# A change to a kernel

A Trainium2 kernel in raw Bass. Each change is traced through the code before it is run; then its result is given, and at the end why.

## The inputs

From the reference program:

~~~python
D_MODEL = 1024
BATCH = 1
SEQ = 512
DEPTH = 1
CHUNK = 64
EPS = 1e-6
ATT_HEADS = 16
ATT_KV_HEADS = 2
HEAD_DIM = 64
ATT_GROUP = ATT_HEADS // ATT_KV_HEADS
ATT_WIDTH = ATT_HEADS * HEAD_DIM
KV_WIDTH = ATT_KV_HEADS * HEAD_DIM
WINDOW = 128
WINDOW_CHUNKS = WINDOW // CHUNK
KEY_BLOCK = (WINDOW_CHUNKS + 1) * CHUNK
ROPE_DIM = HEAD_DIM // 4
ROPE_THETA = 500000.0
SG_BLOCK = 128
SG_GROUPS = 8
SG_WIDTH = 1024
SG_GROUP_WIDTH = SG_WIDTH // SG_GROUPS
N_BRANCHES = 2
IN_SIZES = [ATT_WIDTH, KV_WIDTH, KV_WIDTH, ATT_WIDTH,
            SG_WIDTH, SG_WIDTH, SG_WIDTH,
            N_BRANCHES * D_MODEL]
IN_WIDTH = int(sum(IN_SIZES))
IN_SPLITS = [int(s) for s in np.cumsum(IN_SIZES)[:-1]]
N_META = 16
D_MIX = D_MODEL
D_POOL = D_MIX // 4
POOL_WINDOWS = (2, 4, 8, 16)
POOL_GROUPS = len(POOL_WINDOWS)
POOL_GW = D_POOL // POOL_GROUPS
D_CONV = D_MIX // 4
CONV_K = 31
D_RNN = D_MIX - D_POOL - D_CONV
RG_HEADS = 8
RG_HD = D_RNN // RG_HEADS
RG_CONV_K = 4
RG_C = 8.0
def setup_inputs(seed=0):
    out = dict(first_inputs(seed))
    for name, value in second_inputs(seed + 1).items():
        if name != "x":
            out[name + "_2"] = value
    return out
def setup_inputs(seed=0):
    import zlib
    import numpy as np
    out = dict(_drawn_inputs(seed))
    spreads = {}
    factors = {'b_merge': 23.925,
     'att_sinks': 48.332,
     'sg_ln_g': 8.0,
     'sg_ln_b': 40.453,
     'convb_dw_b_2': 5.869,
     'convb_ln_g_2': 3.67,
     'convb_ln_b_2': 8.0,
     'rg_b_a_2': 62.499,
     'rg_b_x_2': 42.084,
     'sg_b': 3.02}
    for name, (base, spread) in spreads.items():
        noise = np.random.default_rng([zlib.crc32(name.encode()), seed]).standard_normal(out[name].shape)
        drawn = base * np.exp(spread * noise) if base else spread * noise
        out[name] = __import__('jax').numpy.asarray(drawn.astype(out[name].dtype))
    for name, factor in factors.items():
        out[name] = (out[name] * factor).astype(out[name].dtype)
    return out
~~~

## The kernel

This version passes the check below. Parts that the changes do not touch are left out, as marked.

~~~python
import concourse.bass as bass
from concourse import mybir
from contextlib import ExitStack
F32 = mybir.dt.float32
R32 = mybir.dt.float32r
ALU = mybir.AluOpType
ACT = mybir.ActivationFunctionType
AX = mybir.AxisListType
D = 1024
S = 512
NM = 16
SM = S + NM
EPS = 1e-6
KINDS = ("_high", "_low", "_inverse", "_turned", "_products")
class Book:
    def __init__(self, new_sem):
        self.new_sem, self.sems, self.count, self.value = new_sem, {}, {}, {}
    def restart(self):
        self.count = dict.fromkeys(self.count, 0)
    def kind(self, name):
        return next(("all" + k for k in KINDS if name.endswith(k)), name)
    def done(self, name, key=None, by=1):
        kind = self.kind(name)
        if kind not in self.sems:
            self.sems[kind] = self.new_sem("s_" + kind)
        self.count[kind] = self.count.get(kind, 0) + by
        self.value[name, key] = self.count[kind]
        return self.sems[kind], by
class Waits:
    def __init__(self, engine, book):
        self.engine, self.book, self.passed = engine, book, {}
    def wait_ge(self, name, key=None):
        kind = self.book.kind(name)
        value = self.book.value[name, key] if key is not None else self.book.count[kind]
        if self.passed.get(kind, 0) < value:
            self.passed[kind] = value
            self.engine.wait_ge(self.book.sems[kind], value)
class CountOnly:
    def nothing(self, *a, **k):
        return self
# ... lines 41 to 44 left out
    def wait_ge(self, name, key=None):
        pass
def weight_blocks():
    blocks, tiles = [], []
    def cols(nm, r0, c0, n, kk=8, per=2):
# ... lines 50 to 79 left out
        tiles.extend((None, (i, n, h)) for n in range(7) for h in range(2))
    return blocks, tiles
J_Q, J_ZA, J_U, J_V, J_GATE, J_GS, J_SGO, J_WO = 2, 10, 18, 34, 42, 58, 66, 74
J_IN2, J_CG, J_OUT2, J_UP = 82, 92, 96, 104
GATE2, VALUE2, CX2, POOL2 = (82, 86), (83, 87), (84, 85, 88, 89), (90, 91)
ROTATING = (1, 2, 0, 3)
UP_BANKS = (4, 5, 0, 1, 2, 3, 4, 5), (6, 7, 0, 1, 2, 3, 4, 5)
MLP_ORDER = (4, 5, 6, 7, 0, 1, 2, 3)
SWAPPED = [8 + i if i < 8 else i - 8 if i < 16 else i for i in range(32)]
TAPS = 22
P11, P_7, P_5, P12, P_6, P_3, P_4 = range(7)
LOW_BY_DVE = ((P_7, 1), (P12, 1), (P_3, 1))
def build(nc, t):
    with ExitStack() as ctx:
        def sb(name, shape, dt=F32):
            return ctx.enter_context(nc.sbuf_tensor(name, shape, dt))
        b = Book(lambda name: ctx.enter_context(nc.semaphore(name)))
        Fm = sb("Fm", [128, 4, 4224])
        Hl = sb("Hl", [128, 8, 512], R32)
        Ah = sb("Ah", [128, 4224], R32)
        Al = sb("Al", [128, 4224], R32)
        raw = sb("raw", [128, 2, 8, 256])
        whi = sb("whi", [128, 3, 8, 128], R32)
        wlo = sb("wlo", [128, 3, 8, 128], R32)
        P = sb("P", [128, 2048])
# ... lines 105 to 111 left out
        with ExitStack() as first:
            Hh = first.enter_context(nc.sbuf_tensor("Hh", [128, 8, 512], R32))
            M = first.enter_context(nc.sbuf_tensor("M", [128, 5120], R32))
            Vt = first.enter_context(nc.sbuf_tensor("Vt", [128, 4, 2, 128], R32))
        X = sb("X", [128, 8, 512])
        w12_w22 = sb("w12_w22", [128, 3072])
        x_part = sb("x_part", [128, 2048], R32)
        x_sum_7 = sb("x_sum_7", [128, 1024])
        ps = ctx.enter_context(nc.psum_tensor("ps", [128, 8, 512], F32))
        def f(ap):
            return ap.bitcast(F32)
        F1, F2, F3, F4 = (Fm[:, i, 0:4096].rearrange("p (k n) -> p k n", k=8) for i in range(4))
        F1f, F2f, F3f, F4f = (Fm[:, i, 0:4096] for i in range(4))
        A8h = Ah[:, 0:4096].rearrange("p (k n) -> p k n", k=8)
        A8l = Al[:, 0:4096].rearrange("p (k n) -> p k n", k=8)
        AMh = Ah[:, :].rearrange("p (k n) -> p k n", k=8)
# ... lines 128 to 142 left out
        RB = Rb[:, 0:512]
# ... lines 144 to 161 left out
        def q_at(part):
            return qs[part].rearrange("p (j n e c) -> p j n e c", j=4, n=8, e=2)
# ... lines 164 to 199 left out
        cg = A14[:, 4264:6312].rearrange("p (c n) -> p c n", c=4)
        sgt = A14[:, 6312:7368].rearrange("p (c n) -> p c n", c=2)
        cv = A14[:, 7368:8392].rearrange("p (c n) -> p c n", c=2)
        B4 = Fm[:, 3, :]
        xc = B4[:, 0:2112].rearrange("p (c n) -> p c n", c=4)
        w_set = [[B4[:, 2112 + 528 * i:2640 + 528 * i] for i in range(3)],
                 [B4[:, 3696:4224], P[:, 0:528], P[:, 528:1056]]]
# ... lines 207 to 211 left out
        def at_cg(c):
            return ps[:, c, :] if c < 3 else cg[:, c]
        tmpf = tmp[:].rearrange("p i n -> p (i n)")
        ones_r, sums_h, sums_l = Ah[:, 4096:4224], x_part[:, 0:512], x_part[:, 512:1024]
        OT, Z = (F.rearrange("p (t c) -> p t c", t=4) for F in (F1f, F3f))
        Hl_flat = Hl[:].rearrange("p k n -> p (k n)")
        by4 = lambda ap: ap.rearrange("p (k n) -> p k n", k=4)
        by2 = lambda ap: ap.rearrange("p (k n) -> p k n", k=2)
# ... lines 220 to 226 left out
        acc = [by2(F4f[:, 1024 * i:1024 * i + 1024]) for i in range(4)]
        acc_of = {P11: 0, P_7: 1, P_5: 2, P_6: 3}
# ... lines 229 to 231 left out
        blocks, tiles = weight_blocks()
        n_tiles = len(tiles)
        def raw_block(blk):
            _, _, _, kk, per = blocks[blk]
            return raw[:, blk % 2].rearrange("p k n -> p (k n)")[:, 0:1024 * per].rearrange("p (k n) -> p k n", k=kk)
        def quarter(q, r, h):
            return by2(quarters[q, r][:, 1024 * h:1024 * h + 1024])
        def raw_tile(j):
            blk, i = tiles[j]
            if blk is None:
                _, n, h = i
                if n == P_7:
                    return w_sum3[h]
                return quarter(*{P11: (0, 0), P12: (1, 0), P_3: (1, 1)}.get(n, (0, 1)), h)
            n = 1024 // blocks[blk][3]
            return raw_block(blk)[:, :, n * i:n * i + n]
        def tile_rows(j):
            return 2 if tiles[j][0] is None else blocks[tiles[j][0]][3]
        def w_tile(w, j):
            return w[:, j % 3].rearrange("p k n -> p (k n)").rearrange("p (k n) -> p k n", k=tile_rows(j))
        def w_hi(j):
            return w_tile(whi, j)
        def w_lo(j):
            return w_tile(wlo, j)
        def low_ready(j):
            return ("w_low" if tiles[j][0] is None and tiles[j][1][1:] in LOW_BY_DVE else "lo"), j
        def last_tile(blk):
            return max(j for j in range(n_tiles) if tiles[j][0] == blk)
        def pair_banks(j):
            return (0, 1) if (j - J_IN2) % 2 == 0 else (2, 3)
        def up_tile(part, n):
            return J_UP + 22 * part + n
        def down_tile(part, n, h):
            return J_UP + 22 * part + 8 + 2 * n + h
        def down_bank(n, r):
            return 2 * (n % 4) + r
        def x_half(rows, features):
            return X[:, 4 * features:4 * features + 4, 256 * rows:256 * rows + 256]
        def x_operand(n):
            return {P11: x_half(0, 0), P_7: x_sum7, P12: x_half(0, 1), P_4: x_half(1, 1)}.get(n, x_sum)
        def x_slot(part, n):
            return x_parts[(7 * part + n) % 3]
        def y_half(rows, cols):
            return OT[:, 2 * rows:2 * rows + 2, 512 * cols:512 * cols + 512]
        def slot(u):
            return tmp[:, u % 7, 0:512]
        U_Q, U_ZA, U_PV, U_GATE, U_GS, U_SGO, U_META = 2, 10, 18, 34, 42, 50, 58
# ... lines 279 to 294 left out
                    w.wait_ge("lo", last_tile(blk - 2))
# ... lines 296 to 404 left out
        def tensor_program(e, w):
            def product(j, groups, xh, xl, x_ready, ks=range(8), free=(), start=True, stop=True, tail=0, between={}):
                w.wait_ge("hi", j)
                kk = blocks[tiles[j][0]][3]
                ks = list(ks)
                order = []
                for part in (ks[:len(ks) - tail], ks[len(ks) - tail:]):
                    order += [(k, w_hi, x) for k in part for x in (xh, xl)] + [(k, w_lo, xh) for k in part]
                for g, banks in enumerate(groups):
                    for ev in free[g:g + 1]:
                        w.wait_ge(*ev)
                    for n, (k, of, x) in enumerate(order):
                        if (g, n) in between:
                            between[g, n]()
                        w.wait_ge(*x_ready(k))
                        if of is w_lo:
                            w.wait_ge("lo", j)
                        for bk, c0, c1 in banks:
                            mm = e.matmul(ps[:, bk, 0:c1 - c0], of(j)[:, k % kk, 128 * g:128 * g + 128], x[:, k, c0:c1],
                                          start=(start and n == 0), stop=(stop and n == len(order) - 1))
                    mm.then_inc(*b.done("products", (j, g)))
# ... lines 426 to 735 left out
            def mlp_sums():
                w.wait_ge("mlp_ones", 0)
                w.wait_ge("mlp_sums_low", 0)
                for n, x in enumerate((sums_h, sums_l)):
                    mm = e.matmul(ps[:, 6, :], ones_r, x, start=(n == 0), stop=(n == 1))
                mm.then_inc(*b.done("mlp_row_sums", 0))
            def residual(n):
                bk = 7 - n % 2
                if n > 1:
                    w.wait_ge("residual_set", n - 2)
                elif n == 1:
                    w.wait_ge("mlp_mean", 0)
                w.wait_ge("x1_late", n)
                for i in range(4):
                    mm = e.transpose(ps[:, bk, 128 * i:128 * i + 128], F3[:, n, 128 * i:128 * i + 128], ident[:])
                mm.then_inc(*b.done("residual_turned", n))
            def down(part, n):
                xh, xl = x_slot(part, n)
                w.wait_ge("a_high", (part, n))
                for h in range(2):
                    j = down_tile(part, n, h)
                    w.wait_ge("hi", j)
                    ks = (2 * h, 2 * h + 1)
                    for low in range(2):
                        for r in range(2):
                            if h == 0 and low == 0:
                                w.wait_ge(*down_free(part, n, r))
                            for k, x in ([(k, xh) for k in ks] if low else [(k, x) for x in (xh, xl) for k in ks]):
                                if x is xl:
                                    w.wait_ge("a_low", (part, n))
                                if low:
                                    w.wait_ge(*low_ready(j))
                                of = w_lo if low else w_hi
                                mm = e.matmul(ps[:, down_bank(n, r), :], x[:, k, 128 * r:128 * r + 128], of(j)[:, k % 2],
                                              start=(h == 0 and low == 0 and k == 0 and x is xh), stop=(h == 1 and low == 1 and k == 3))
                            if low and (h or r):
                                mm.then_inc(*b.done("products", (j, r)))
            def down_free(part, n, r):
                if n >= 4:
                    return "down_out", (part, n - 4, r)
                if part == 0 and n == 3:
                    return "residual_set", 7
                return "drained", up_tile(part, (2, 4, 6, 0)[n] + r)
            for part in range(4):
                for n in range(8):
                    j = up_tile(part, n)
                    bk = UP_BANKS[min(part, 1)][n]
                    if part:
                        free = [("down_out", (part - 1, 3 + n // 2, n % 2))]
                    else:
                        free = [("drained", j - 6)] if n >= 6 else [("x1_late", bk)] if bk < 4 else [("conv_low", bk - 4)]
                    product(j, [[(bk, 0, 512)]], A8h, A8l, lambda k: ("u3_low", k), MLP_ORDER, free=free)
                    if part == 0 and n == 2:
                        mlp_sums()
                    if part == 0 and 3 <= n < 7:
# ... lines 791 to 794 left out
            xh, xl = x_slot(3, P_4)
            w.wait_ge("a_low", (3, P_4))
            order = [(k, w_hi, x) for k in range(4) for x in (xh, xl)] + [(k, w_lo, xh) for k in range(4)]
            for r, c0, c1, bk in ((0, 0, 512, 4), (1, 0, 256, 5), (1, 256, 512, 6)):
                if bk == 6:
                    w.wait_ge("down_out", (3, 3, 0))
                else:
                    w.wait_ge(*down_free(3, P_4, r))
                for m, (k, of, x) in enumerate(order):
                    j = down_tile(3, P_4, k // 2)
                    w.wait_ge("hi", j)
                    if of is w_lo:
                        w.wait_ge(*low_ready(j))
                    mm = e.matmul(ps[:, bk, 0:c1 - c0], x[:, k, 128 * r:128 * r + 128], of(j)[:, k % 2, c0:c1],
                                  start=(m == 0), stop=(m == 11))
                mm.then_inc(*b.done("last_products", (2 + r, c0 // 256)))
        def scalar_program(e, w):
            def copy(out, src, scale=1.0):
                return e.activation(out, src, ACT.Copy, scale=scale)
            def cast(j):
                blk, i = tiles[j]
                if blk is not None:
                    w.wait_ge(f"raw_in{blk % 2}", blk)
                else:
                    part, n, h = i
                    if n in (P11, P12, P_3):
                        w.wait_ge(f"quarter{int(n != P11)}{int(n == P_3)}_in", part)
                    else:
                        w.wait_ge({P_7: "w_sum7", P_5: "w_sum5", P_6: "w_sum6", P_4: "w_sum4"}[n], (part, h))
                if j >= 3:
                    w.wait_ge("products", (j - 3, 1 if tiles[j - 3][0] is None else {8: 0, 4: 1, 2: 3}[tile_rows(j - 3)]))
                copy(w_hi(j), raw_tile(j)).then_inc(*b.done("hi", j))
            def x_high(k):
                w.wait_ge("gn_set", 0)
                w.wait_ge("x_turned", k)
                copy(Hh[:, k], ps[:, 4 + k % 4, :], g_n[:, k:k + 1]).then_inc(*b.done("x_high", k))
            def first_high(i):
                w.wait_ge("first_in1", 0)
                copy(whi[:, i, 4:8], raw_block(0)[:, 4:8, 128 * i:128 * i + 128]).then_inc(*b.done("hi", i))
            def identity(key):
                copy(id_r, ident[:]).then_inc(*b.done("id_set", key))
# ... lines 836 to 1223 left out
            def residual(n):
                w.wait_ge("x1_late", 3)
                w.wait_ge("residual_turned", n)
                src = ps[:, 7 - n % 2, :].rearrange("p (t c) -> p t c", t=4)
                copy(OT[:, :, 128 * n:128 * n + 128], src).then_inc(*b.done("residual_set", n))
            def a_high(part, n):
                if n in (P11, P12, P_4):
                    w.wait_ge("act_set", (part, 3 if n == P11 else 7))
                else:
                    w.wait_ge("x_sum", (part, n))
                if (part, n) > (0, 2):
                    before = 7 * part + n - 3
                    w.wait_ge("products", (down_tile(before // 7, before % 7, 1), 1))
                else:
                    w.wait_ge("products", (J_UP - 1, 3))
                copy(x_slot(part, n)[0], x_operand(n)).then_inc(*b.done("a_high", (part, n)))
            cast(106)
            w.wait_ge("products", (J_UP - 1, 3))
            copy(ones_r, ones[:]).then_inc(*b.done("mlp_ones", 0))
            for n in range(4):
# ... lines 1244 to 1249 left out
            cast(108)
            w.wait_ge("mlp_inverse", 0)
            e.activation(RB, RB, ACT.Sqrt).then_inc(*b.done("mlp_factor", 0))
            for n in range(3, 7):
                cast(up_tile(0, n) + 2)
                residual(2 * n - 6)
                residual(2 * n - 5)
                if n > 4:
                    a_high(0, n - 5)
            cast(up_tile(0, 7) + 2)
            for part in range(4):
                if part:
                    for n in range(8):
                        cast(up_tile(part, n) + 2)
                        if n in (5, 6):
                            a_high(part, n - 5)
                for i in range(14):
                    if part < 3 or i < 12:
                        cast(down_tile(part, 0, i) + 2)
                    for n in {1: (P_5,), 2: (P12,), 4: (P_6,), 8: (P_3,), 9: (P_4,)}.get(i, ()):
                        a_high(part, n)
            def square(r, c0, n, o, total):
                return e.activation(F2f[:, o:o + n], OT[:, r, c0:c0 + n], ACT.Square, accum_out=total)
# ... lines 1273 to 1283 left out
            for r in range(4):
                w.wait_ge(*(("down_out", (3, P12, r)) if r < 2 else ("y22_set", 0)))
                square(r, 512 * (r // 2), 512, 512 * r, ssq[:, 2 * r:2 * r + 1]).then_inc(*b.done("first_square", r))
            for r in range(2):
# ... lines 1288 to 1297 left out
        def vector_program(e, w):
            def step():
                return b.done("vector_step")
            def low(out, src, high):
                return e.tensor_tensor(out, src, f(high), ALU.subtract)
            def scaled(out, bk, R, j):
                e.tensor_tensor(out, ps[:, bk, :], R, ALU.mult).then_inc(*b.done("drained", j))
# ... lines 1305 to 1642 left out
                e.tensor_tensor(F3[:, n], ps[:, ROTATING[n % 4], :], F4[:, n], ALU.add).then_inc(*b.done("drained", j))
# ... lines 1644 to 1687 left out
                e.tensor_tensor(half(out), ps[:, b0:b1 + 1, 0:264], half(Rb[:]), ALU.mult).then_inc(*b.done("drained", j))
# ... lines 1689 to 1762 left out
                e.tensor_tensor(at_cg(c), ps[:, c, :], Rb[:, 16:SM], ALU.mult).then_inc(*b.done("drained", j))
# ... lines 1764 to 1888 left out
                e.tensor_tensor(F3[:, m], ps[:, m % 4, :], F3[:, m], ALU.add).then_inc(*b.done("x1_late", m))
            def u3_low(m):
                w.wait_ge("u3_high", m)
                e.scalar_tensor_tensor(A8l[:, m], F3[:, m], g_u[:, m:m + 1], f(A8h[:, m]), ALU.mult,
                                       ALU.subtract).then_inc(*b.done("u3_low", m))
            for m in (4, 0):
                x1_late(m)
# ... lines 1896 to 1909 left out
            w.wait_ge("mlp_row_sums", 0)
            e.tensor_scalar(RB, ps[:, 6, :], 1.0 / D, EPS, ALU.mult, ALU.add).then_inc(*b.done("mlp_mean", 0))
            w.wait_ge("mlp_mean", 0)
            e.reciprocal(RB, RB).then_inc(*b.done("mlp_inverse", 0))
            def act(part, n):
                j, y = up_tile(part, n), X[:, n]
                if n == 0:
                    w.wait_ge(*(("a_low", (part - 1, P_4)) if part else ("products", (J_UP - 1, 3))))
                w.wait_ge("products", (j, 0))
                w.wait_ge("mlp_factor", 0)
                scaled(y, UP_BANKS[min(part, 1)][n], RB, j)
                w.wait_ge("drained", j)
                e.scalar_tensor_tensor(y, y, 0.0, y, ALU.max, ALU.mult).then_inc(*b.done("act_set", (part, n)))
            def x_sums(part, n):
                one, other, old = {P_7: (x_half(1, 0), x_half(0, 0), None), P_5: (x_half(1, 0), x_half(1, 1), None),
                                   P_6: (x_half(0, 0), x_sum, P_5), P_3: (x_half(0, 1), x_sum, P_6)}[n]
                w.wait_ge("act_set", (part, 3 if n == P_7 else 7))
                if old is not None:
                    w.wait_ge("a_low", (part, old))
                elif part:
                    w.wait_ge("a_low", (part - 1, P_3))
                e.tensor_tensor(x_operand(n), one, other, ALU.subtract).then_inc(*b.done("x_sum", (part, n)))
            def a_low(part, n):
                w.wait_ge("a_high", (part, n))
                low(x_slot(part, n)[1], x_operand(n), x_slot(part, n)[0]).then_inc(*b.done("a_low", (part, n)))
            def w_sum(part, n, h):
                out = w_sum3[h] if n == P_7 else quarter(0, 1, h)
                if n == P_7:
                    w.wait_ge("quarter01_in", part)
                    w.wait_ge("quarter11_in", part)
                    if part:
                        w.wait_ge(*low_ready(down_tile(part - 1, P_7, h)))
                elif n == P_5:
                    w.wait_ge("w_sum7", (part, h))
                    w.wait_ge("quarter00_in", part)
                else:
                    w.wait_ge("quarter10_in", part)
                    w.wait_ge(*low_ready(down_tile(part, P_5 if n == P_6 else P_6, h)))
                other = {P_7: (1, 1), P_5: (0, 0), P_6: (1, 1), P_4: (1, 0)}[n]
                name = {P_7: "w_sum7", P_5: "w_sum5", P_6: "w_sum6", P_4: "w_sum4"}[n]
                e.tensor_tensor(out, quarter(0, 1, h), quarter(*other, h), ALU.add).then_inc(*b.done(name, (part, h)))
            def w_low(part, n, h):
                j = down_tile(part, n, h)
                w.wait_ge("hi", j)
                low(w_lo(j), raw_tile(j), w_hi(j)).then_inc(*b.done("w_low", j))
            def add(y, x, op=ALU.add):
                e.tensor_tensor(y, y, x, op).then_inc(*step())
                w.wait_ge("vector_step")
            def out(part, n):
                for r in range(2):
                    bank = ps[:, down_bank(n, r), :]
                    y = (acc[acc_of[n]][:, r] if n in acc_of else
                         y_half(0, 0)[:, r] if n == P12 else y_half(0, 1)[:, r] if n == P_3 else y_half(1, 0)[:, r])
                    w.wait_ge("products", (down_tile(part, n, 1), r))
                    signal = b.done("down_out", (part, n, r))
                    if n in acc_of and part == 0:
                        e.tensor_copy(y, bank).then_inc(*signal)
                    else:
                        if n not in acc_of and part == 0:
                            w.wait_ge("residual_set", 7)
                        elif part:
                            w.wait_ge("down_out", (part - 1, n, r))
                        e.tensor_tensor(y, bank, y, ALU.add).then_inc(*signal)
            def last_out(n):
                for r in range(2):
                    bank = ps[:, down_bank(n, r), :]
                    w.wait_ge("products", (down_tile(3, n, 1), r))
                    signal = b.done("down_out", (3, n, r))
                    if n == P_6:
                        w.wait_ge("down_out", (3, P11, r))
                        e.tensor_tensor(acc[3][:, r], bank, acc[0][:, r], ALU.subtract).then_inc(*signal)
                        continue
                    if n in (P11, P12):
                        y, y2 = y_half(0, 0)[:, r], None
                    else:
                        y, y2 = y_half(1, 1)[:, r], y_half(1, 0)[:, r] if n == P_7 else y_half(0, 1)[:, r]
                    w.wait_ge("vector_step")
                    e.tensor_tensor(y, y, bank, ALU.add).then_inc(*(signal if n == P12 else step()))
                    if n == P11:
                        e.tensor_copy(acc[0][:, r], bank).then_inc(*signal)
                    elif n != P12:
                        e.tensor_tensor(y2, y2, bank, ALU.subtract if n == P_7 else ALU.add).then_inc(*signal)
            def spread_sums():
                add(acc[3], acc[0], ALU.subtract)
                add(y_half(0, 0), acc[0])
                add(acc[2], acc[3])
                add(y_half(0, 1), acc[2])
                add(y_half(1, 1), acc[2])
                add(y_half(1, 1), acc[1])
                add(y_half(1, 0), acc[1], ALU.subtract)
                add(y_half(1, 0), acc[3], ALU.subtract)
            for part in range(4):
                last = part == 3
                if part:
                    out(part - 1, P_4)
                for n in range(4):
                    act(part, n)
                x_sums(part, P_7)
                act(part, 4)
                a_low(part, P11)
                w_sum(part, P_7, 0)
                act(part, 5)
                a_low(part, P_7)
                w_sum(part, P_7, 1)
                act(part, 6)
                if last:
                    spread_sums()
                w_sum(part, P_5, 0)
                w_sum(part, P_5, 1)
                act(part, 7)
                x_sums(part, P_5)
                a_low(part, P_5)
                w_low(part, P_7, 1)
                last_out(P11) if last else out(part, P11)
                a_low(part, P12)
                x_sums(part, P_6)
                last_out(P_7) if last else out(part, P_7)
                w_sum(part, P_6, 0)
                w_sum(part, P_6, 1)
                a_low(part, P_6)
                w_low(part, P12, 1)
                last_out(P_5) if last else out(part, P_5)
                x_sums(part, P_3)
                last_out(P12) if last else out(part, P12)
                a_low(part, P_3)
                w_sum(part, P_4, 0)
                w_low(part, P_3, 1)
                if not last:
                    out(part, P_6)
                    w_sum(part, P_4, 1)
                    a_low(part, P_4)
                    out(part, P_3)
            w_sum(3, P_4, 1)
            last_out(P_6)
            a_low(3, P_4)
            def times_g(r, c0, n, name, key):
                e.tensor_tensor(Z[:, r, c0:c0 + n], OT[:, r, c0:c0 + n], gl[:, c0:c0 + n], ALU.mult).then_inc(
                    *b.done(name, key))
            def first_mean(r):
                w.wait_ge("first_square", r)
                e.tensor_scalar(v4[:, r:r + 1], ssq[:, 2 * r:2 * r + 1], 1.0 / D, EPS, ALU.mult, ALU.add).then_inc(
                    *b.done("first_mean", r))
            def last_add(r, i, bk, c0, n):
                y = OT[:, r, c0:c0 + n]
                w.wait_ge(*(("products", (down_tile(3, P_3, 1), r)) if r < 2 else ("last_products", (r, i))))
                e.tensor_tensor(y, ps[:, bk, 0:n], y, ALU.add).then_inc(*b.done("last_added", (r, i)))
                w.wait_ge("last_added", (r, i))
                times_g(r, c0, n, "last_times", r if (r, i) != (3, 0) else (r, i))
            def last_mean(r, i):
                so_far, mean = v4[:, r:r + 1], v4[:, 4 + r:5 + r]
                last = r < 3 or i == 1
                total = R3[:, 0:1] if i else ssq[:, 2 * r + 1:2 * r + 2]
                w.wait_ge("last_square", (r, i))
                w.wait_ge(*(("vector_step",) if i else ("first_mean", r)))
                e.scalar_tensor_tensor(mean if last else so_far, total, 1.0 / D, so_far, ALU.mult, ALU.add).then_inc(
                    *step())
                if last:
                    w.wait_ge("vector_step")
                    e.reciprocal(mean, mean).then_inc(*b.done("final_inverse", r))
            def scale_left(r):
                cut = 512 if r < 3 else 640
                w.wait_ge("final_factor", r)
                w.wait_ge("first_times", r)
                w.wait_ge("last_times", r)
                e.tensor_scalar(Z[:, r, 0:cut], Z[:, r, 0:cut], R4[:, r:r + 1], None, ALU.mult).then_inc(
                    *b.done("scaled_left", r))
            w.wait_ge("down_out", (3, P_6, 1))
            add(y_half(0, 1), acc[3])
            w.wait_ge("final_g_in", 0)
            for r in range(2):
                times_g(r, 0, 512, "first_times", r)
            e.tensor_tensor(y_half(1, 1), y_half(1, 1), acc[3], ALU.add).then_inc(*b.done("y22_set", 0))
            add(y_half(1, 0), acc[3], ALU.subtract)
            w.wait_ge("y22_set", 0)
            for r in range(2, 4):
                times_g(r, 512, 512, "first_times", r)
            for r in range(2):
                last_add(r, 0, down_bank(P_3, r), 512, 512)
            for r in range(4):
                first_mean(r)
            for r in range(2):
                last_mean(r, 0)
            for r in range(2):
                scale_left(r)
            last_add(2, 0, 4, 0, 512)
            last_mean(2, 0)
            scale_left(2)
            last_add(3, 0, 5, 0, 256)
            last_mean(3, 0)
            last_add(3, 1, 6, 256, 256)
            last_mean(3, 1)
            scale_left(3)
        def gpsimd_program(e, w):
            def first_low(i, h):
                w.wait_ge(*(("hi", i) if h else ("first_hi_v", i)))
                for part in range(2 * h, 2 * h + 2):
                    k = slice(2 * part, 2 * part + 2)
                    ins = e.tensor_tensor(wlo[:, i, k], raw_block(0)[:, k, 128 * i:128 * i + 128], f(whi[:, i, k]),
                                          ALU.subtract)
                    ins.then_inc(*b.done("lo", ("first", i, part)))
                if h:
                    b.value["lo", i] = b.count["lo"]
            def low(j):
                kk = tile_rows(j)
                n = 1024 // kk
                if low_ready(j)[0] != "lo":
                    return
                w.wait_ge("hi", j)
                for part in range(4):
                    cut = ((slice(part * kk // 4, (part + 1) * kk // 4), slice(None)) if kk >= 4
                           else (slice(None), slice(part * n // 4, (part + 1) * n // 4)))
                    ins = e.tensor_tensor(w_lo(j)[:, *cut], raw_tile(j)[:, *cut], f(w_hi(j))[:, *cut], ALU.subtract)
                ins.then_inc(*b.done("lo", j))
# ... lines 2123 to 2208 left out
_INS = ["x", "norm_g", "w_in", "b_merge", "att_sinks", "sg_w", "sg_b", "sg_ln_g", "sg_ln_b", "w_att_out", "w_sg_out",
# ... lines 2210 to 2228 left out
def kernel(**inputs):
# ... lines 2230 to 2237 left out
    for name, a in named.items():
        a = _np.ascontiguousarray(a)
        arrays[f"in_{name}"] = a
        t[name] = nc.dram_tensor(f"in_{name}", a.shape, _mybir.dt.from_np(a.dtype), kind="ExternalInput").ap()
    t["out"] = nc.dram_tensor("out_0", (1, S, D), _mybir.dt.float32, kind="ExternalOutput").ap()
# ... lines 2243 to 2246 left out
~~~

## The check

Each version is built for the chip and then run in the instruction-level simulator with its race detector on. The run must end, and the outputs must be finite and agree with the reference within bounds. A version can fail by a data race, a semaphore race, a deadlock, NaN or inf, wrong values, a read of memory that it has not written, or a refusal by the build. The simulator fills memory that was never written with NaN and refuses most reads of bytes that still belong to an earlier tile. The race detector takes semaphore waits and drains, with what follows from them, as order. Queue order serves between TensorE's matmuls and transposes, except in the row-tile case below; on another engine it does not order a compute instruction's write after an earlier compute instruction's read, whatever the distance. It also counts as data races, when nothing orders them, two engines on one PSUM bank and 32-partition quadrant, reads included; two matmuls from different row tiles of one tiling mode into one bank and quadrant; and two Pool instructions in which different Q7 cores both read or both write the same 16 partitions, the cores being counted from each operand's start partition. A wait on an engine's compute instruction covers its earlier compute instructions. Most reads of SBUF or PSUM bytes last written under another tensor's name are refused, padding included.

## Change 1, to the kernel above

~~~diff
--- before.py
+++ after.py
@@ -83,18 +83,16 @@
 J_IN2, J_CG, J_OUT2, J_UP = 82, 92, 96, 104
 GATE2, VALUE2, CX2, POOL2 = (82, 86), (83, 87), (84, 85, 88, 89), (90, 91)
 ROTATING = (1, 2, 0, 3)
-UP_BANKS = (4, 5, 0, 1, 2, 3, 4, 5), (6, 7, 0, 1, 2, 3, 4, 5)
 MLP_ORDER = (4, 5, 6, 7, 0, 1, 2, 3)
 SWAPPED = [8 + i if i < 8 else i - 8 if i < 16 else i for i in range(32)]
 TAPS = 22
 P11, P_7, P_5, P12, P_6, P_3, P_4 = range(7)
-LOW_BY_DVE = ((P_7, 1), (P12, 1), (P_3, 1))
 def build(nc, t):
     with ExitStack() as ctx:
         def sb(name, shape, dt=F32):
             return ctx.enter_context(nc.sbuf_tensor(name, shape, dt))
         b = Book(lambda name: ctx.enter_context(nc.semaphore(name)))
-        Fm = sb("Fm", [128, 4, 4224])
+        Fm = sb("Fm", [128, 3, 4224])
         Hl = sb("Hl", [128, 8, 512], R32)
         Ah = sb("Ah", [128, 4224], R32)
         Al = sb("Al", [128, 4224], R32)
@@ -113,15 +111,17 @@
             Hh = first.enter_context(nc.sbuf_tensor("Hh", [128, 8, 512], R32))
             M = first.enter_context(nc.sbuf_tensor("M", [128, 5120], R32))
             Vt = first.enter_context(nc.sbuf_tensor("Vt", [128, 4, 2, 128], R32))
+            F3f = first.enter_context(nc.sbuf_tensor("F3", [128, 4096], F32))[:]
         X = sb("X", [128, 8, 512])
         w12_w22 = sb("w12_w22", [128, 3072])
         x_part = sb("x_part", [128, 2048], R32)
         x_sum_7 = sb("x_sum_7", [128, 1024])
+        w_more = sb("w_more", [128, 2, 2, 1024], R32)
         ps = ctx.enter_context(nc.psum_tensor("ps", [128, 8, 512], F32))
         def f(ap):
             return ap.bitcast(F32)
-        F1, F2, F3, F4 = (Fm[:, i, 0:4096].rearrange("p (k n) -> p k n", k=8) for i in range(4))
-        F1f, F2f, F3f, F4f = (Fm[:, i, 0:4096] for i in range(4))
+        F1f, F2f, F4f = (Fm[:, i, 0:4096] for i in range(3))
+        F1, F2, F3, F4 = (F.rearrange("p (k n) -> p k n", k=8) for F in (F1f, F2f, F3f, F4f))
         A8h = Ah[:, 0:4096].rearrange("p (k n) -> p k n", k=8)
         A8l = Al[:, 0:4096].rearrange("p (k n) -> p k n", k=8)
         AMh = Ah[:, :].rearrange("p (k n) -> p k n", k=8)
@@ -200,7 +200,7 @@
         cg = A14[:, 4264:6312].rearrange("p (c n) -> p c n", c=4)
         sgt = A14[:, 6312:7368].rearrange("p (c n) -> p c n", c=2)
         cv = A14[:, 7368:8392].rearrange("p (c n) -> p c n", c=2)
-        B4 = Fm[:, 3, :]
+        B4 = Fm[:, 2, :]
         xc = B4[:, 0:2112].rearrange("p (c n) -> p c n", c=4)
         w_set = [[B4[:, 2112 + 528 * i:2640 + 528 * i] for i in range(3)],
                  [B4[:, 3696:4224], P[:, 0:528], P[:, 528:1056]]]
@@ -213,7 +213,7 @@
             return ps[:, c, :] if c < 3 else cg[:, c]
         tmpf = tmp[:].rearrange("p i n -> p (i n)")
         ones_r, sums_h, sums_l = Ah[:, 4096:4224], x_part[:, 0:512], x_part[:, 512:1024]
-        OT, Z = (F.rearrange("p (t c) -> p t c", t=4) for F in (F1f, F3f))
+        OT, Z = (F.rearrange("p (t c) -> p t c", t=4) for F in (F1f, X[:].rearrange("p k n -> p (k n)")))
         Hl_flat = Hl[:].rearrange("p k n -> p (k n)")
         by4 = lambda ap: ap.rearrange("p (k n) -> p k n", k=4)
         by2 = lambda ap: ap.rearrange("p (k n) -> p k n", k=2)
@@ -247,14 +247,18 @@
             return raw_block(blk)[:, :, n * i:n * i + n]
         def tile_rows(j):
             return 2 if tiles[j][0] is None else blocks[tiles[j][0]][3]
-        def w_tile(w, j):
-            return w[:, j % 3].rearrange("p k n -> p (k n)").rearrange("p (k n) -> p k n", k=tile_rows(j))
+        def w_place(part, j):
+            m = j - J_UP - 8
+            w = (whi, wlo)[part][:, (j if m < 0 else J_UP + 8 + m % 5) % 3].rearrange("p k n -> p (k n)")
+            if m >= 0 and m % 5 > 2:
+                w = w_more[:, m % 5 - 3, part]
+            return w.rearrange("p (k n) -> p k n", k=tile_rows(j))
         def w_hi(j):
-            return w_tile(whi, j)
+            return w_place(0, j)
         def w_lo(j):
-            return w_tile(wlo, j)
+            return w_place(1, j)
         def low_ready(j):
-            return ("w_low" if tiles[j][0] is None and tiles[j][1][1:] in LOW_BY_DVE else "lo"), j
+            return ("w_low" if tiles[j][0] is None else "lo"), j
         def last_tile(blk):
             return max(j for j in range(n_tiles) if tiles[j][0] == blk)
         def pair_banks(j):
@@ -263,8 +267,14 @@
             return J_UP + 22 * part + n
         def down_tile(part, n, h):
             return J_UP + 22 * part + 8 + 2 * n + h
-        def down_bank(n, r):
-            return 2 * (n % 4) + r
+        def up_bank(part, n):
+            if part == 0 and n < 2:
+                return 4 + n
+            return 2 * ((9 * part + n // 2) % 2) + n % 2
+        def down_bank(part, n, r):
+            if n in (P_3, P_4):
+                return (4 if n == P_3 else 6) + r
+            return 2 * ((9 * part + 4 + n) % 2) + r
         def x_half(rows, features):
             return X[:, 4 * features:4 * features + 4, 256 * rows:256 * rows + 256]
         def x_operand(n):
@@ -751,6 +761,7 @@
                 mm.then_inc(*b.done("residual_turned", n))
             def down(part, n):
                 xh, xl = x_slot(part, n)
+                kept = n in (P_3, P_4)
                 w.wait_ge("a_high", (part, n))
                 for h in range(2):
                     j = down_tile(part, n, h)
@@ -758,33 +769,39 @@
                     ks = (2 * h, 2 * h + 1)
                     for low in range(2):
                         for r in range(2):
-                            if h == 0 and low == 0:
+                            if h == 0 and low == 0 and not (kept and part):
                                 w.wait_ge(*down_free(part, n, r))
                             for k, x in ([(k, xh) for k in ks] if low else [(k, x) for x in (xh, xl) for k in ks]):
                                 if x is xl:
                                     w.wait_ge("a_low", (part, n))
                                 if low:
-                                    w.wait_ge(*low_ready(j))
+                                    w.wait_ge("w_low", j)
                                 of = w_lo if low else w_hi
-                                mm = e.matmul(ps[:, down_bank(n, r), :], x[:, k, 128 * r:128 * r + 128], of(j)[:, k % 2],
-                                              start=(h == 0 and low == 0 and k == 0 and x is xh), stop=(h == 1 and low == 1 and k == 3))
+                                first = h == 0 and low == 0 and k == 0 and x is xh
+                                last = h == 1 and low == 1 and k == 3
+                                mm = e.matmul(ps[:, down_bank(part, n, r), :], x[:, k, 128 * r:128 * r + 128],
+                                              of(j)[:, k % 2], start=(first and not (kept and part)),
+                                              stop=(last and not (kept and part < 3)))
                             if low and (h or r):
                                 mm.then_inc(*b.done("products", (j, r)))
             def down_free(part, n, r):
-                if n >= 4:
-                    return "down_out", (part, n - 4, r)
-                if part == 0 and n == 3:
-                    return "residual_set", 7
-                return "drained", up_tile(part, (2, 4, 6, 0)[n] + r)
+                if n == P_4:
+                    return "residual_set", 7 - r
+                if n == P_3:
+                    return "drained", up_tile(0, r)
+                if n in (P11, P_7):
+                    return "drained", up_tile(part, (4 if n == P11 else 6) + r)
+                return "down_out", (part, {P_5: P11, P12: P_7, P_6: P_5}[n], r)
             for part in range(4):
                 for n in range(8):
-                    j = up_tile(part, n)
-                    bk = UP_BANKS[min(part, 1)][n]
-                    if part:
-                        free = [("down_out", (part - 1, 3 + n // 2, n % 2))]
+                    if part == 0:
+                        free = (("conv_low", n) if n < 2 else ("x1_late", n) if n < 4 else ("x1_late", n - 4) if n < 6
+                                else ("drained", up_tile(0, n - 4)))
                     else:
-                        free = [("drained", j - 6)] if n >= 6 else [("x1_late", bk)] if bk < 4 else [("conv_low", bk - 4)]
-                    product(j, [[(bk, 0, 512)]], A8h, A8l, lambda k: ("u3_low", k), MLP_ORDER, free=free)
+                        free = (("down_out", (part - 1, P12 if n < 2 else P_6, n % 2)) if n < 4 else
+                                ("drained", up_tile(part, n - 4)))
+                    product(up_tile(part, n), [[(up_bank(part, n), 0, 512)]], A8h, A8l, lambda k: ("u3_low", k), MLP_ORDER,
+                            free=[free])
                     if part == 0 and n == 2:
                         mlp_sums()
                     if part == 0 and 3 <= n < 7:
@@ -795,18 +812,16 @@
             xh, xl = x_slot(3, P_4)
             w.wait_ge("a_low", (3, P_4))
             order = [(k, w_hi, x) for k in range(4) for x in (xh, xl)] + [(k, w_lo, xh) for k in range(4)]
-            for r, c0, c1, bk in ((0, 0, 512, 4), (1, 0, 256, 5), (1, 256, 512, 6)):
-                if bk == 6:
-                    w.wait_ge("down_out", (3, 3, 0))
-                else:
-                    w.wait_ge(*down_free(3, P_4, r))
+            for r, c0, c1, bk in ((0, 0, 512, 6), (1, 0, 256, 7), (1, 256, 512, down_bank(3, P12, 0))):
+                if bk < 4:
+                    w.wait_ge("down_out", (3, P12, 0))
                 for m, (k, of, x) in enumerate(order):
                     j = down_tile(3, P_4, k // 2)
                     w.wait_ge("hi", j)
                     if of is w_lo:
-                        w.wait_ge(*low_ready(j))
+                        w.wait_ge("w_low", j)
                     mm = e.matmul(ps[:, bk, 0:c1 - c0], x[:, k, 128 * r:128 * r + 128], of(j)[:, k % 2, c0:c1],
-                                  start=(m == 0), stop=(m == 11))
+                                  start=(m == 0 and bk < 4), stop=(m == 11))
                 mm.then_inc(*b.done("last_products", (2 + r, c0 // 256)))
         def scalar_program(e, w):
             def copy(out, src, scale=1.0):
@@ -821,8 +836,13 @@
                         w.wait_ge(f"quarter{int(n != P11)}{int(n == P_3)}_in", part)
                     else:
                         w.wait_ge({P_7: "w_sum7", P_5: "w_sum5", P_6: "w_sum6", P_4: "w_sum4"}[n], (part, h))
-                if j >= 3:
-                    w.wait_ge("products", (j - 3, 1 if tiles[j - 3][0] is None else {8: 0, 4: 1, 2: 3}[tile_rows(j - 3)]))
+                m = j - J_UP - 8
+                before = j - 5 if m >= 5 else j - 3
+                if m in (3, 4):
+                    w.wait_ge("residual_turned", 7)
+                elif before >= 0:
+                    group = 1 if tiles[before][0] is None else {8: 0, 4: 1, 2: 3}[tile_rows(before)]
+                    w.wait_ge("products", (before, group))
                 copy(w_hi(j), raw_tile(j)).then_inc(*b.done("hi", j))
             def x_high(k):
                 w.wait_ge("gn_set", 0)
@@ -1250,23 +1270,35 @@
             cast(108)
             w.wait_ge("mlp_inverse", 0)
             e.activation(RB, RB, ACT.Sqrt).then_inc(*b.done("mlp_factor", 0))
-            for n in range(3, 7):
+            def act_square(part, n):
+                w.wait_ge("drained", up_tile(part, n))
+                e.activation(X[:, n], X[:, n], ACT.Square).then_inc(*b.done("act_set", (part, n)))
+            for n in range(3, 8):
                 cast(up_tile(0, n) + 2)
-                residual(2 * n - 6)
-                residual(2 * n - 5)
-                if n > 4:
+                if n < 7:
+                    residual(2 * n - 6)
+                    residual(2 * n - 5)
+                for i in {3: (0, 1), 4: (2, 3), 5: (4, 5), 6: (6,)}.get(n, ()):
+                    act_square(0, i)
+                if n in (5, 6):
                     a_high(0, n - 5)
-            cast(up_tile(0, 7) + 2)
             for part in range(4):
                 if part:
                     for n in range(8):
-                        cast(up_tile(part, n) + 2)
+                        cast(up_tile(part, n) + 4)
+                        if n:
+                            act_square(part, n - 1)
                         if n in (5, 6):
                             a_high(part, n - 5)
+                act_square(part, 7)
+                if part == 0:
+                    cast(down_tile(0, 0, 0) + 2)
+                    cast(down_tile(0, 0, 0) + 3)
                 for i in range(14):
-                    if part < 3 or i < 12:
-                        cast(down_tile(part, 0, i) + 2)
-                    for n in {1: (P_5,), 2: (P12,), 4: (P_6,), 8: (P_3,), 9: (P_4,)}.get(i, ()):
+                    j = down_tile(part, 0, 0) + i + 4
+                    if j < n_tiles:
+                        cast(j)
+                    for n in {1: (P_5,), 2: (P12,), 4: (P_6,), 7: (P_3,), 8: (P_4,)}.get(i, ()):
                         a_high(part, n)
             def square(r, c0, n, o, total):
                 return e.activation(F2f[:, o:o + n], OT[:, r, c0:c0 + n], ACT.Square, accum_out=total)
@@ -1912,14 +1944,13 @@
             w.wait_ge("mlp_mean", 0)
             e.reciprocal(RB, RB).then_inc(*b.done("mlp_inverse", 0))
             def act(part, n):
-                j, y = up_tile(part, n), X[:, n]
+                j = up_tile(part, n)
                 if n == 0:
                     w.wait_ge(*(("a_low", (part - 1, P_4)) if part else ("products", (J_UP - 1, 3))))
                 w.wait_ge("products", (j, 0))
                 w.wait_ge("mlp_factor", 0)
-                scaled(y, UP_BANKS[min(part, 1)][n], RB, j)
-                w.wait_ge("drained", j)
-                e.scalar_tensor_tensor(y, y, 0.0, y, ALU.max, ALU.mult).then_inc(*b.done("act_set", (part, n)))
+                e.scalar_tensor_tensor(X[:, n], ps[:, up_bank(part, n), :], 0.0, RB, ALU.max, ALU.mult).then_inc(
+                    *b.done("drained", j))
             def x_sums(part, n):
                 one, other, old = {P_7: (x_half(1, 0), x_half(0, 0), None), P_5: (x_half(1, 0), x_half(1, 1), None),
                                    P_6: (x_half(0, 0), x_sum, P_5), P_3: (x_half(0, 1), x_sum, P_6)}[n]
@@ -1948,8 +1979,8 @@
                 other = {P_7: (1, 1), P_5: (0, 0), P_6: (1, 1), P_4: (1, 0)}[n]
                 name = {P_7: "w_sum7", P_5: "w_sum5", P_6: "w_sum6", P_4: "w_sum4"}[n]
                 e.tensor_tensor(out, quarter(0, 1, h), quarter(*other, h), ALU.add).then_inc(*b.done(name, (part, h)))
-            def w_low(part, n, h):
-                j = down_tile(part, n, h)
+            def w_low(part, i):
+                j = down_tile(part, 0, 0) + i
                 w.wait_ge("hi", j)
                 low(w_lo(j), raw_tile(j), w_hi(j)).then_inc(*b.done("w_low", j))
             def add(y, x, op=ALU.add):
@@ -1957,22 +1988,18 @@
                 w.wait_ge("vector_step")
             def out(part, n):
                 for r in range(2):
-                    bank = ps[:, down_bank(n, r), :]
-                    y = (acc[acc_of[n]][:, r] if n in acc_of else
-                         y_half(0, 0)[:, r] if n == P12 else y_half(0, 1)[:, r] if n == P_3 else y_half(1, 0)[:, r])
+                    bank = ps[:, down_bank(part, n, r), :]
+                    y = y_half(0, 0)[:, r] if n == P12 else acc[acc_of[n]][:, r]
                     w.wait_ge("products", (down_tile(part, n, 1), r))
                     signal = b.done("down_out", (part, n, r))
-                    if n in acc_of and part == 0:
+                    if n != P12 and part == 0:
                         e.tensor_copy(y, bank).then_inc(*signal)
                     else:
-                        if n not in acc_of and part == 0:
-                            w.wait_ge("residual_set", 7)
-                        elif part:
-                            w.wait_ge("down_out", (part - 1, n, r))
+                        w.wait_ge(*(("down_out", (part - 1, n, r)) if part else ("residual_set", 7)))
                         e.tensor_tensor(y, bank, y, ALU.add).then_inc(*signal)
             def last_out(n):
                 for r in range(2):
-                    bank = ps[:, down_bank(n, r), :]
+                    bank = ps[:, down_bank(3, n, r), :]
                     w.wait_ge("products", (down_tile(3, n, 1), r))
                     signal = b.done("down_out", (3, n, r))
                     if n == P_6:
@@ -1999,49 +2026,53 @@
                 add(y_half(1, 0), acc[1], ALU.subtract)
                 add(y_half(1, 0), acc[3], ALU.subtract)
             for part in range(4):
-                last = part == 3
-                if part:
-                    out(part - 1, P_4)
+                send = last_out if part == 3 else lambda n, part=part: out(part, n)
                 for n in range(4):
                     act(part, n)
                 x_sums(part, P_7)
                 act(part, 4)
                 a_low(part, P11)
                 w_sum(part, P_7, 0)
+                w_sum(part, P_7, 1)
                 act(part, 5)
                 a_low(part, P_7)
-                w_sum(part, P_7, 1)
-                act(part, 6)
-                if last:
-                    spread_sums()
                 w_sum(part, P_5, 0)
                 w_sum(part, P_5, 1)
+                act(part, 6)
+                if part == 3:
+                    spread_sums()
+                w_low(part, 0)
+                w_low(part, 1)
                 act(part, 7)
+                w_low(part, 2)
                 x_sums(part, P_5)
+                w_low(part, 3)
                 a_low(part, P_5)
-                w_low(part, P_7, 1)
-                last_out(P11) if last else out(part, P11)
+                w_low(part, 4)
+                send(P11)
+                w_low(part, 5)
                 a_low(part, P12)
+                w_sum(part, P_6, 0)
                 x_sums(part, P_6)
-                last_out(P_7) if last else out(part, P_7)
-                w_sum(part, P_6, 0)
+                send(P_7)
+                w_low(part, 6)
                 w_sum(part, P_6, 1)
+                w_low(part, 7)
                 a_low(part, P_6)
-                w_low(part, P12, 1)
-                last_out(P_5) if last else out(part, P_5)
+                send(P_5)
+                w_low(part, 8)
                 x_sums(part, P_3)
-                last_out(P12) if last else out(part, P12)
+                w_low(part, 9)
+                w_sum(part, P_4, 0)
+                send(P12)
+                w_low(part, 10)
                 a_low(part, P_3)
-                w_sum(part, P_4, 0)
-                w_low(part, P_3, 1)
-                if not last:
-                    out(part, P_6)
-                    w_sum(part, P_4, 1)
-                    a_low(part, P_4)
-                    out(part, P_3)
-            w_sum(3, P_4, 1)
-            last_out(P_6)
-            a_low(3, P_4)
+                w_sum(part, P_4, 1)
+                w_low(part, 11)
+                send(P_6)
+                w_low(part, 12)
+                a_low(part, P_4)
+                w_low(part, 13)
             def times_g(r, c0, n, name, key):
                 e.tensor_tensor(Z[:, r, c0:c0 + n], OT[:, r, c0:c0 + n], gl[:, c0:c0 + n], ALU.mult).then_inc(
                     *b.done(name, key))
@@ -2084,19 +2115,20 @@
             for r in range(2, 4):
                 times_g(r, 512, 512, "first_times", r)
             for r in range(2):
-                last_add(r, 0, down_bank(P_3, r), 512, 512)
+                last_add(r, 0, down_bank(3, P_3, r), 512, 512)
             for r in range(4):
                 first_mean(r)
             for r in range(2):
                 last_mean(r, 0)
             for r in range(2):
                 scale_left(r)
-            last_add(2, 0, 4, 0, 512)
+            last_add(2, 0, 6, 0, 512)
             last_mean(2, 0)
             scale_left(2)
-            last_add(3, 0, 5, 0, 256)
+            last_add(3, 0, 7, 0, 256)
+            add(OT[:, 3, 256:512], ps[:, 7, 256:512])
             last_mean(3, 0)
-            last_add(3, 1, 6, 256, 256)
+            last_add(3, 1, down_bank(3, P12, 0), 256, 256)
             last_mean(3, 1)
             scale_left(3)
         def gpsimd_program(e, w):
~~~

### Trace

1. The hunks, in order.
- `UP_BANKS` and `LOW_BY_DVE` are removed; `Fm` goes from 4 rows to 3.
- `F3` becomes its own tensor in the `first` stack; `w_more` is new; F4 and `B4` become `Fm[:, 2]`.
- `Z` moves from F3 to `X`.
- `w_place` gives five weight slots from tile 112 on; `low_ready` is `w_low` for every down tile.
- `up_bank` and `down_bank(part, n, r)` are new; P_3 keeps banks 4, 5 and P_4 keeps banks 6, 7 over all parts.
- TensorE gets new `start`/`stop`, `down_free` and `free`; the last products go to banks 6, 7 and `down_bank(3, P12, 0)`.
- `cast` waits on tile j-5, or on `residual_turned` 7.
- ScalarE gains `act_square`, which now increments `act_set`; casts run further ahead.
- VectorE `act` is one instruction; `w_low`, `out` and the part loop are reordered; an `add` from bank 7 is new.

2. Space and aliasing, bytes per partition. Hh 16384 + M 20480 + Vt 4096 = 40960, then F3 16384. After the stack closes: X 16384 + w12_w22 12288 + x_part 8192 + x_sum_7 4096 = 40960, then `w_more` 16384. If freed bytes are reused in order, `w_more` lies exactly on F3. `Fm` shrinks by 16896, so the total does not grow. Is F3 still being read at the first write to `w_more`? That write is `cast(115)`, m = 3, behind `residual_turned` 7, the last printed transpose of F3. TensorE waited for every `u3_low` in product 104, so those VectorE reads are ordered too. The F3 reads in `mlp_square` are left out.

3. Weight slots. For m = 0, 1, 2 the slot is (112 + m) % 3 = 1, 2, 0, equal to j % 3, and the wait is on j-3. For m ≥ 5 the slot repeats every 5 tiles and the wait is on j-5. When tile j-5 is a down tile, the key is group 1, which `if low and (h or r)` increments for both h. `w_lo(j)` is written behind `hi` j and inherits that wait.

4. PSUM banks.
- Part 0 up: 4, 5, 2, 3, 0, 1, 2, 3. Tiles 6 and 7 wait for `drained` of tiles 2 and 3, the same banks.
- Part 0 down: P11 on 0/1 (drained 4, 5), P_7 on 2/3 (drained 6, 7), P_5 on 0/1, P12 on 2/3, P_6 on 0/1, each behind the `down_out` of the previous user.
- P_3 on 4/5 waits for drained 0, 1. P_4 on bank 6 waits for `residual_set` 7 (bank 7 - 1 = 6), and on bank 7 for `residual_set` 6.
- Part 1 up: 2, 3, 0, 1, 2, 3, 0, 1, behind P12 (2/3) and P_6 (0/1) of part 0.
- Part 3 has the parity of part 1, so `down_bank(3, P12, 0)` is 0, freed by `down_out (3, P12, 0)`.
Each reuse names its last reader.

5. Kept sums. Banks 4 to 7 get `start` only in part 0, and no later printed matmul with `start` touches them. The last products add into bank 6 and bank 7 columns 0:256; columns 256:512 go to bank 0 with `start`. The new `add` takes the three-part sum from `ps[:, 7, 256:512]` after `last_add(3, 0, ...)` has waited for `last_products (3, 0)`, the last write to bank 7. The Trainium skill, "PSUM — Partial Sum Buffer", states that `last_mm` has no observable effect on hardware and that hardware allows a synchronised read of a partial sum. The arithmetic holds.

6. New `act`. It computes max(ps, 0) · RB, and ScalarE squares it. RB is positive, so this equals relu(ps · RB)². One PSUM input and one SBUF input are legal on VectorE. Overwriting X in later parts is behind `a_low (part - 1, P_4)`, which follows the last `a_high` and the squares before it. `Z` in X is first written after `add(y_half(0, 1), acc[3])` waits on `vector_step`, which covers `a_low(3, P_4)`.

7. Neighbours of `act_square` in part 0. ScalarE order:
- n = 3: cast 109, residual 0, 1, act_square 0, 1.
- n = 4: cast 110, residual 2, 3, act_square 2, 3.
- n = 5: cast 111, residual 4, 5, act_square 4, act_square 5, then `a_high(0, 0)`.
- n = 6: cast 112, residual 6, 7, act_square 6, then `a_high(0, 1)`.
VectorE order: act 0 to 3, `x_sums(0, P_7)`, `act(0, 4)`, `a_low(0, P11)`, two `w_sum`, `act(0, 5)`, `a_low(0, P_7)`, two `w_sum`, `act(0, 6)`.
Trips n = 3 and n = 4 run: `drained` 104 to 107 come from acts 0 to 3, and `x_sums(0, P_7)` gets `act_set (0, 3)` from trip 4.

8. Can `act_square(0, 5)` pass its wait? It runs `w.wait_ge("drained", up_tile(part, n))` with key 109. That increment comes from `act(0, 5)`, through `*b.done("drained", j)`. In front of `act(0, 5)` on VectorE stands `a_low(0, P11)` with `w.wait_ge("a_high", (part, n))`, key (0, 0). ScalarE issues `a_high(0, n - 5)` in trip 5 after the loop `for i in {... 5: (4, 5) ...}`, that is, after `act_square(0, 5)`. The same skill page states that the ScalarE and VectorE queues are strict FIFO. Every printed increment of `drained` is on VectorE, and `a_high` (0, 0) is the ScalarE copy. ScalarE waits for `act(0, 5)`, VectorE waits for `a_high(0, 0)`, and each lies behind the other's wait. The cycle is closed on every schedule. In the passing version trip 5 held no wait on `drained`, so `a_high(0, 0)` went out freely.

9. Trip 6 repeats the shape: `act_square(0, 6)` needs `act(0, 6)`, which stands behind `a_low(0, P_7)`, which needs `a_high(0, 1)`, issued after that square. It is never reached.

10. The remaining places. In parts 1 to 3 trip n squares tile n - 1: trip 5 squares tile 4 and then issues `a_high(part, 0)`, matching VectorE's act 4 followed by `a_low(P11)`. Trip 6 casts tile 136 behind `w_sum7 (1, 0)`, which follows that `a_low`. In the down loop `a_high` of P_5, P12, P_6, P_3 and P_4 follow casts 117, 118, 120, 123 and 124. Those casts wait on products 112, 113, 115, 118 and 119, whose `w_low` come earlier on VectorE than the matching `a_low`. No cycle there. `w_low` shares `all_low` with other printed VectorE increments only.

11. Left out: `load_quarter`, `load_block`, the rest of `gpsimd_program` and the TensorE lines that call `residual` and `down`; nothing is assumed about them.

12. Weighing. Slots, banks and kept sums close on printed lines; aliasing rests also on the guess in step 2 and on the left-out `mlp_square`. The cycle of step 8 is certain and is met in part 0 of the MLP, before the first use of `w_more` and before any kept sum. The forecast is that the kernel builds and the run stops with ScalarE waiting on `drained` 109 and VectorE waiting on `a_high (0, 0)`.

Verdict before the run: it deadlocks (chance of passing: 2 in 100).

### Result

The version deadlocked.

~~~text
DeadlockException: Deadlock detected!
simulate(): machine quiescent with 20 timeline(s) still parked — deadlock:
  core 0 I-1278: parked on SemWait { wait: SyncWait { sync_type: semaphore, id: 178, ant_name: Some("s_drained"), wait_mode: sem_ge_imm, wait_value: Some(94), wait_reg: None }, receive_overhead_ns: 8 }
  core 0 I-235: parked on SemWait { wait: SyncWait { sync_type: semaphore, id: 227, ant_name: Some("s_w_sum5"), wait_mode: sem_ge_imm, wait_value: Some(2), wait_reg: None }, receive_overhead_ns: 0 }
  core 0 I-3096: parked on SemWait { wait: SyncWait { sync_type: semaphore, id: 123, ant_name: Some("s_all_high"), wait_mode: sem_ge_imm, wait_value: Some(114), wait_reg: None }, receive_overhead_ns: 7 }
  core 0 I-4294: parked on SemWait { wait: SyncWait { sync_type: semaphore, id: 124, ant_name: Some("s_hi"), wait_mode: sem_ge_imm, wait_value: Some(127), wait_reg: None }, receive_overhead_ns: 35 }
[cut]
~~~

## Trying a fix

Steps 8 and 9 found it. `s_drained` 94 is likely ScalarE in `act_square(0, 5)`; `s_all_high` 114 is likely VectorE in `a_low(0, P11)`. `s_hi` 127 and `s_w_sum5` 2 are likely waits behind them. Squares 5 and 6 must each move one trip later.

~~~diff
--- before.py
+++ after.py
@@ -1279,5 +1279,5 @@
                     residual(2 * n - 6)
                     residual(2 * n - 5)
-                for i in {3: (0, 1), 4: (2, 3), 5: (4, 5), 6: (6,)}.get(n, ()):
+                for i in {3: (0, 1), 4: (2, 3), 5: (4,), 6: (5,), 7: (6,)}.get(n, ()):
                     act_square(0, i)
                 if n in (5, 6):
~~~

Trip 5 now issues `a_high(0, 0)` before square 5, and trip 6 issues `a_high(0, 1)` before square 6, so acts 5 and 6 become reachable. Casts 112 and 113 still precede square 7, as `w_low(0, 0)` and `w_low(0, 1)` need. The patch adds no count or bytes. The risk is a fault the deadlock hid: a left-out quarter load, the reuse of F3 by `w_more`, or the kept sums. The printed orders close, which weighs towards passing. Chance of passing: 80 in 100.

The patched version passed the check.

The two runs bear out the cycle of step 8, though the deadlock never reached that of step 9, and the second run shows no further fault in the simulator; the patched version was not run on a chip. The patch cures the fault and keeps the change; squares 5 and 6 come one trip later. "must each move one trip later" is too strong: putting each behind its trip's `a_high` would do by the printed lines. The engines behind the message stay guesses.

## Why change 1 failed

A wait may not stand, in its engine's queue, in front of an increment that the awaited producer still needs. Both queues are strict FIFO, as the Trainium skill, "PSUM — Partial Sum Buffer", states; the cycle itself comes from the code.

Before the change, VectorE squared inside `act`, and the printed trip held no wait on `drained`.

A chip would hang too (not run): the Trainium skill, "Debugging Trainium Hangs", names unsatisfiable semaphore waits as a cause.

The trace in hindsight. Step 8 decided it, on the order set out in step 7; both hold. The second cycle of step 9 is real in the failing code, was never reached, and is absent from the patched version. Step 2 rested on a guess, "If freed bytes are reused in order", and on the left-out `mlp_square`. The patched version keeps those allocations, the slots, banks and kept sums, and its pass bears out steps 2 to 6 for the simulator only; it does not show that the guess about the layout in step 2 is right. It also keeps the ScalarE order for parts 1 to 3 traced in step 10, which ran without a deadlock. The message leaves the engines named in step 12 likely, not confirmed.

To carry over. When a step moves to another engine and brings a new wait there, lay the queues side by side for every trip, the specially scheduled ones included. Check that no increment the producer still needs, directly or through another engine, is issued behind the new wait.
